# A change to a kernel

A Trainium2 kernel in Tile for eight cores. Each change is traced through the code before it is run; then its result is given, and at the end why.

## The inputs

From the reference program:

~~~python
D_MODEL = 1024
BATCH = 1
SEQ = 256
DEPTH = 2
D_MIX = D_MODEL
HG_HEADS = 4
HG_DK = 128
HG_DV = 128
HG_W = HG_HEADS * HG_DV
HG_CHUNK = 64
NSA_HEADS = 8
NSA_KV_HEADS = 2
NSA_DH = 64
NSA_G = NSA_HEADS // NSA_KV_HEADS
NSA_W = NSA_HEADS * NSA_DH
KV_W = NSA_KV_HEADS * NSA_DH
CMP_BLOCK = 32
CMP_STRIDE = 16
CMP_HIDDEN = 128
SLC_BLOCK = 64
SLC_TOPK = 16
SLC_Q_BLOCK = 64
WINDOW = 512
Q_BLOCK = 128
FORCE_SCORE = 1e4
ROPE_THETA = 500000.0
ROPE_DIM = NSA_DH // 4
PLE_DIM = 256
RMS_EPS = 1e-6
IN_SPLITS = (HG_W,) * 5 + (NSA_W,) + (KV_W,) * 6 + (3 * NSA_HEADS, NSA_W)
IN_COLS = 5 * HG_W + NSA_W + 6 * KV_W + 3 * NSA_HEADS + NSA_W
kernel_name = "hymba_hgrn2_nsa_trunk"
_drawn_inputs = setup_float32
def setup_float32(seed: int = 0) -> dict:
    key = jax.random.key(0)
    ks = jax.random.split(key, 16)
    n = jax.random.normal
    f32 = jnp.float32
    return {
        "x": n(ks[0], (BATCH, SEQ, D_MODEL), f32),
        "p": n(ks[1], (DEPTH, BATCH, SEQ, PLE_DIM), f32),
        "norm_g": 1.0 + 0.05 * n(ks[2], (DEPTH, D_MODEL), f32),
        "w_in": n(ks[3], (DEPTH, D_MODEL, IN_COLS), f32) * D_MODEL ** -0.5,
        "hgrn_lb": 0.5 * n(ks[4], (DEPTH, HG_HEADS * HG_DK), f32),
        "hgrn_onorm_g": 1.0 + 0.05 * n(ks[5], (DEPTH, HG_DV), f32),
        "nsa_qnorm_g": 1.0 + 0.05 * n(ks[6], (DEPTH, NSA_DH), f32),
        "nsa_knorm_g": 1.0 + 0.05 * n(ks[7], (DEPTH, 3, NSA_DH), f32),
        "cmp_pe": 0.1 * n(ks[8], (DEPTH, 2, CMP_BLOCK, NSA_DH), f32),
        "cmp_w1": n(ks[9], (DEPTH, 2, CMP_BLOCK * NSA_DH, CMP_HIDDEN), f32) * (CMP_BLOCK * NSA_DH) ** -0.5,
        "cmp_w2": n(ks[10], (DEPTH, 2, CMP_HIDDEN, NSA_DH), f32) * CMP_HIDDEN ** -0.5,
        "w_out": n(ks[11], (DEPTH, D_MIX, D_MODEL), f32) * (0.5 * D_MIX ** -0.5),
        "ple_norm_g": 1.0 + 0.05 * n(ks[12], (DEPTH, D_MODEL), f32),
        "w_pg": n(ks[13], (DEPTH, D_MODEL, D_MODEL), f32) * D_MODEL ** -0.5,
        "w_pp": n(ks[14], (DEPTH, PLE_DIM, D_MODEL), f32) * (0.5 * PLE_DIM ** -0.5),
    }
def setup_float32(seed=0):
    import zlib
    import numpy as np
    out = dict(_drawn_inputs(seed))
    spreads = {}
    factors = {'norm_g': 3.066,
     'hgrn_onorm_g': 7.117,
     'nsa_qnorm_g': 8.0,
     'nsa_knorm_g': 8.0,
     'cmp_pe': 7.868,
     'ple_norm_g': 24.582}
    for name, (base, spread) in spreads.items():
        noise = np.random.default_rng([zlib.crc32(name.encode()), seed]).standard_normal(out[name].shape)
        drawn = base * np.exp(spread * noise) if base else spread * noise
        out[name] = __import__('jax').numpy.asarray(drawn.astype(out[name].dtype))
    for name, factor in factors.items():
        out[name] = (out[name] * factor).astype(out[name].dtype)
    return out
def setup_inputs():
    return {k: jnp.asarray(v).astype(jnp.bfloat16) for k, v in setup_float32(0).items()}
~~~

## The kernel

This version passes the check below.

~~~python
import numpy as np
import concourse.bass as bass
from concourse import mybir
F32, BF, F16 = mybir.dt.float32, mybir.dt.bfloat16, mybir.dt.float16
AF = mybir.ActivationFunctionType
OP = mybir.AluOpType
AX = mybir.AxisListType
EPS = 1e-6
G8 = [list(range(8))]
ALL = ("core_a", "core_b", "hbm")
LEV = (1, 2, 4, 8, 16, 32)
def input_shard_spec():
    return {"p": (None, None, ALL, None)}
def bc(ap, axis, n):
    a = ap.unsqueeze(axis)
    s = list(a.shape)
    s[axis] = n
    return a.to_broadcast(s)
def custom(ap, off, dims):
    return bass.AP(tensor=ap.tensor, offset=ap.offset + off, ap=[list(ap.ap[0])] + [list(d) for d in dims])
def tables():
    i = np.arange(128)
    ident = np.eye(128, dtype=np.float32)
    lev = [ident]
    s = i[:, None]
    for h in LEV:
        j = np.arange(64)
        t = ((j // h) * 2 * h + h + j % h)[None, :]
        lev.append(((s // (2 * h) == t // (2 * h)) & ((s // h) % 2 == 0)).astype(np.float32))
    h16 = np.concatenate([ident, -ident] + lev, 1).astype(np.float16)
    tri = np.where(i[None, :] <= i[:, None], 0.0, -1e30).astype(np.float32)
    neg1 = np.concatenate([np.zeros((128, 128), np.float32), tri], 1)
    c = np.arange(16)
    q = np.arange(256)
    ok = (16 * c[None, :] + 31 <= q[:, None]) & (c[None, :] < 15)
    cn = np.where(ok, 0.0, -1e30).astype(np.float32)
    cn[:, 15] = -60000.0
    cneg = cn.reshape(2, 128, 16).transpose(1, 0, 2).reshape(128, 32)
    cnegT = np.zeros((128, 256), np.float32)
    cnegT[0:16] = cn.T
    b16 = np.concatenate([ident, neg1, tri.T, cneg, cnegT], 1).astype(mybir.dt.np(BF))
    pos = np.arange(256, dtype=np.float32)
    inv = (np.float32(500000.0) ** (-np.arange(0, 16, 2, dtype=np.float32) / np.float32(16))).astype(np.float32)
    ang = (pos[:, None] * inv[None, :]).astype(np.float32)
    co, si = np.cos(ang), np.sin(ang)
    C = np.concatenate([co, co], 1).reshape(2, 128, 16).transpose(1, 0, 2)
    S = np.concatenate([-si, si], 1).reshape(2, 128, 16).transpose(1, 0, 2)
    blk = (i[:, None] % 32 == i[None, :] % 32).astype(np.float32)
    f32 = np.concatenate([blk, C.reshape(128, 32), S.reshape(128, 32)], 1).astype(np.float32)
    return b16, h16, f32
def kernel(tc, ins, outs):
    nc = tc.nc
    V, A, P, T, SP = nc.vector, nc.scalar, nc.gpsimd, nc.tensor, nc.sync
    b16, h16, f32 = tables()
    tb = nc.inline_tensor(b16, name="tab_b")
    th = nc.inline_tensor(h16, name="tab_h")
    tf = nc.inline_tensor(f32, name="tab_f")
    with tc.sbuf_pool(name="sb", bufs=1) as sb, tc.psum_pool(name="ps", bufs=1) as ps, tc.manual_schedule():
        cnt = [0]
        def S(shape, dt=F32, tag=None):
            cnt[0] += 1
            return sb.tile(list(shape), dt, name=f"s{cnt[0]}", tag=tag or f"s{cnt[0]}")
        def B(i, shape=(128, 512), dt=F32):
            cnt[0] += 1
            return ps.tile(list(shape), dt, name=f"p{cnt[0]}", tag=f"b{i}")
        def mm(out, l, r, st=True, sp=True, tp=None):
            kw = {} if tp is None else {"tile_position": tp}
            return T.matmul(out, lhsT=l, rhs=r, start=st, stop=sp, skip_group_check=True, **kw)
        xs = S([128, 2, 1024], BF)
        X = ins["x"][0].rearrange("(t p) d -> p t d", p=128)
        SP.dma_start(out=xs[:, 0, :], in_=X[:, 0, :])
        A.dma_start(out=xs[:, 1, :], in_=X[:, 1, :])
        ch = S([128, 768], F16)
        A.dma_start(out=ch[:, 0:256], in_=th[:, 0:256])
        idh, nidh, m0 = ch[:, 0:128], ch[:, 128:256], ch[:, 256:384]
        masks = ch[:, 384:768].rearrange("p (l t) -> p l t", l=6)
        var = S([128, 2], F32)
        V.memset(var[:], 1.0)
        A.activation(var[:, 0:1], var[:, 1:2], AF.Square)
        mhalf = S([128, 2], F32)
        P.memset(mhalf[:], -0.5)
        pdm = S([128, 1], F32)
        P.memset(pdm[:], 1.0)
        P.tensor_tensor(pdm[:], pdm[:], mhalf[:, 0:1], OP.pow)
        rows = S([36, 128], BF)
        P.dma_start(out=rows[0:16, :], in_=ins["norm_g"][:, :].rearrange("l (k p) -> (l k) p", p=128))
        P.dma_start(out=rows[16:32, :], in_=ins["ple_norm_g"][:, :].rearrange("l (k p) -> (l k) p", p=128))
        P.dma_start(out=rows[32:34, :], in_=ins["hgrn_onorm_g"][:, :])
        gq = S([128, 2, 64], BF)
        P.dma_start(out=gq[:], in_=ins["nsa_qnorm_g"][:, :].unsqueeze(0).to_broadcast([128, 2, 64]))
        gk = S([128, 2, 192], BF)
        P.dma_start(out=gk[:], in_=ins["nsa_knorm_g"][:, :, :].rearrange("l b d -> l (b d)").unsqueeze(0).to_broadcast([128, 2, 192]))
        pidr = nc.partition_id()
        pid = pidr
        pe_s = S([128, 64], BF)
        P.dma_start(out=pe_s[:], in_=ins["cmp_pe"][:, :, :, :].rearrange("l k t d -> (l k t) d"))
        cw2 = S([128, 4, 64], BF)
        P.dma_start(out=cw2[:], in_=ins["cmp_w2"][:, :, :, :].rearrange("l k h d -> h (l k) d"))
        cb = S([128, 800], BF)
        cf = S([128, 192], F32)
        blk = cf[:, 0:128]
        ropC = cf[:, 128:160].rearrange("p (t c) -> p t c", t=2)
        ropS = cf[:, 160:192].rearrange("p (t c) -> p t c", t=2)
        idb, neg1, triT = cb[:, 0:128], cb[:, 128:384], cb[:, 384:512]
        tri = cb[:, 256:384]
        cneg = cb[:, 512:544].rearrange("p (t c) -> p t c", t=2)
        cnegT = cb[0:16, 544:800]
        junk = S([128, 1024], BF)
        for t in range(2):
            A.activation(junk[:], xs[:, t, :], AF.Square, scale=1.0 / 32, accum_out=var[:, t:t + 1])
        A.dma_start(out=cf[:], in_=tf[:, :])
        A.dma_start(out=cb[:], in_=tb[:, :])
        isN = SP.snap(pid // 4)
        r = SP.snap(pid % 4)
        r2 = SP.snap(r // 2)
        rN = SP.snap(isN * r)
        r2N = SP.snap(isN * r2)
        base = SP.snap((r - rN) * 128)
        wts = [S([128, 8, 664], BF) for _ in range(2)]
        def lin(h0, n0, per):
            return nc.s_assert_within(h0 + isN * (n0 - h0) + base + (rN if per == 128 else r2N) * per, 0, 4376 - per)
        ko = [SP.snap(lin(512 + 64 * j, 3328 + 256 * j, 64)) for j in range(2)]
        lbr = S([2, 128], BF)
        pend = []
        def ldma(dst, src):
            SP.dma_start(out=dst, in_=src)
            pend.append(dst)
            if len(pend) > 3:
                SP.keepalive_nop([SP.lower_ap(pend[-4])])
        of = {}
        def load_w(l):
            W = ins["w_in"][l].rearrange("(k p) n -> p k n", p=128)
            def ld(o, n, src):
                ldma(wts[l][:, :, o:o + n], W[:, :, bass.ds(src, n)])
            for j in range(2):
                ld(128 + 64 * j, 64, ko[j])
            if not of:
                of["q"] = SP.snap(lin(0, 2560, 128))
            ld(0, 128, of["q"])
            if "v" not in of:
                of["v"] = [SP.snap(lin(1024 + 64 * j, 3456 + 256 * j, 64)) for j in range(2)]
            for j in range(2):
                ld(256 + 64 * j, 64, of["v"][j])
            ldma(wts[l][:, :, 384:408], W[:, :, 3840:3864])
            if l == 0:
                SP.dma_start(out=lbr[:], in_=ins["hgrn_lb"][:, bass.ds(r * 128, 128)])
                SP.dma_start(out=ch[:, 256:768], in_=th[:, 256:768])
                of["c"] = [SP.snap(lin(1536 + 64 * j, 3072 + 128 * j, 64)) for j in range(2)]
                of["z"] = SP.snap(lin(2048, 3864, 128))
            for j in range(2):
                ld(408 + 64 * j, 64, of["c"][j])
            if l == 0:
                load_rest(0)
        def load_rest(l):
            W = ins["w_in"][l].rearrange("(k p) n -> p k n", p=128)
            def ldz():
                SP.dma_start(out=wts[l][:, :, 536:664], in_=W[:, :, bass.ds(of["z"], 128)])
            with tc.If(pidr < 4) as c:
                ldz()
            with c.Else():
                load_cw1(l)
                ldz()
        cw1 = [S([128, 32, 128], BF) for _ in range(2)]
        wo = [S([128, 1024], BF), S([128, 8, 1024], BF)]
        wg = [S([128, 8, 1024], BF) for _ in range(2)]
        wp = [S([128, 2, 1024], BF) for _ in range(2)]
        def load_cw1(l):
            for q in range(2):
                for kv in range(2):
                    W = ins["cmp_w1"][l, kv].rearrange("(t d) h -> d t h", d=64)
                    ldma(cw1[l][kv * 64:kv * 64 + 64, 16 * q:16 * q + 16], W[:, 16 * q:16 * q + 16])
        def load_big(dst, src, nk):
            W = src.rearrange("(k p) n -> p k n", p=128)
            for k in range(nk):
                ldma(dst[:, k, :], W[:, k, :])
        load_w(0)
        xo = S([128, 256], BF)
        for j in range(4):
            SP.dma_start(out=xo[32 * j:32 * j + 32, :], in_=ins["x"][0, bass.ds(pid * 32, 32), 256 * j:256 * j + 256])
        psb = S([32, 2, 256], BF)
        SP.dma_start(out=psb[:], in_=ins["p"][:, 0].rearrange("l t e -> t l e"))
        ldma(wo[0][:], ins["w_out"][0, bass.ds(pid * 128, 128), :])
        load_big(wp[0], ins["w_pp"][0], 2)
        load_big(wg[0], ins["w_pg"][0], 8)
        load_w(1)
        oneh = S([128, 128], F16)
        epsc = S([128, 1], F32)
        ones1 = S([128, 1], F32)
        o128 = S([128, 1], BF)
        KT = S([128, 2, 2, 256], F16)
        kcB = S([128, 2, 16], F16)
        VCB = S([64, 128], F16)
        P16 = S([128, 2, 2, 32], F16)
        ec = S([128, 2, 2, 16], F32)
        Vv = S([128, 2, 2, 65], F16)
        KC = [S([128, 288], F16) for _ in range(2)]
        jb = B(6, (128, 512))
        def warm(n, w=256):
            for _ in range(n):
                mm(jb[:, 0:w], ch[:, 0:128], ch[:, 0:w])
        dx = S([128, 2, 128], F16)
        hg0 = S([128, 8, 8, 32], F16)
        gcol = S([128, 34], F32)
        pt = B(7, (128, 34))
        V.memset(oneh[:], 1.0)
        V.memset(epsc[:], EPS)
        V.memset(ones1[:], 1.0)
        V.memset(o128[:], 1.0 / 128)
        V.memset(KT[:], 0.0)
        V.memset(kcB[:], 0.0)
        V.memset(VCB[:], 0.0)
        V.memset(P16[:], 0.0)
        V.memset(ec[:], 1e-30)
        V.memset(Vv[:], 1.0)
        vn = V.snap(pidr % 4 * 2)
        warm(6)
        xT = [[B(2 * t + i, (128, 4, 128)) for i in range(2)] for t in range(2)]
        vare = S([128, 2], F32)
        for t in range(2):
            V.tensor_scalar(vare[:, t:t + 1], var[:, t:t + 1], EPS, None, OP.add)
            P.tensor_tensor(vare[:, t:t + 1], vare[:, t:t + 1], mhalf[:, 0:1], OP.pow)
            V.tensor_scalar(dx[:, t, :], idh, vare[:, t:t + 1], None, OP.mult)
            if t == 0:
                mm(pt[:], rows[0:34, :], idh[0:34, 0:34])
                warm(2, 128)
                V.tensor_copy(gcol[:], pt[:])
            for k in range(8):
                mm(xT[t][k // 4][:, k % 4, :], xs[:, t, k * 128:k * 128 + 128], dx[:, t, :])
        for t in range(2):
            for i in range(2):
                if t == 0 and i == 1:
                    for k in range(4, 8):
                        A.activation(hg0[:, k, 0:4, :].rearrange("p r c -> p (r c)"), xT[0][1][:, k - 4, :], AF.Copy, scale=gcol[:, k:k + 1])
                else:
                    V.tensor_tensor(hg0[:, 4 * i:4 * i + 4, 4 * t:4 * t + 4, :].rearrange("p k r c -> p k (r c)"), xT[t][i][:], bc(gcol[:, 4 * i:4 * i + 4], 2, 128), OP.mult)
        def setup_late():
            pl = B(5, (128, 2), BF)
            T.transpose(pl[:], lbr[:], idb[0:2, 0:2])
            lbt = S([128, 2], F32)
            V.tensor_copy(lbt[:], pl[:])
            lbc = S([128, 4], F32)
            P.memset(lbc[:, 0:2], 0.5)
            dl = S([128, 1], F32)
            P.tensor_tensor(dl[:], lbt[:, 1:2], lbt[:, 0:1], OP.subtract)
            A.activation(dl[:], dl[:], AF.Tanh, scale=0.5)
            P.tensor_scalar(lbc[:, 3:4], dl[:], -0.25, 0.25, OP.mult, OP.add)
            P.tensor_scalar(lbc[:, 2:3], lbc[:, 3:4], -1.0, 1.0, OP.mult, OP.add)
            nb = S([128, 2], F32)
            P.tensor_scalar(nb[:, 0:1], lbc[:, 1:2], -1.0, None, OP.mult)
            P.tensor_scalar(nb[:, 1:2], lbc[:, 3:4], -1.0, None, OP.mult)
            return lbc, nb
        Gv = S([128, 2, 4, 64], F32)
        for l in range(2):
            P.tensor_scalar(Gv[:, l, 0:2, :], bc(gq[:, l, :], 1, 2), 0.125, None, OP.mult)
            P.tensor_copy(Gv[:, l, 2:4, :], gk[:, l, 64:192].rearrange("p (b d) -> p b d", b=2))
        gkc = S([16, 2, 64], F32)
        P.tensor_scalar(gkc[:], gk[0:16, :, 0:64], 0.5, None, OP.mult)
        gon4 = S([128, 2], F32)
        P.tensor_scalar(gon4[:], gcol[:, 32:34], 0.25, None, OP.mult)
        def pe_setup():
            pp_ = B(7, (128, 128), BF)
            T.transpose(pp_[0:64, :], pe_s[:], idb)
            for l in range(2):
                for kv in range(2):
                    A.activation(KC[l][kv * 64:kv * 64 + 64, 256:288], pp_[0:64, l * 64 + kv * 32:l * 64 + kv * 32 + 32], AF.Copy)
        lbs = []
        def odd(ap, h):
            return ap.rearrange("p (b two c) -> p b two c", two=2, c=h)[:, :, 1, :]
        def hgrn(l, hg, yT):
            w = wts[l]
            if l == 0:
                lbs.append(setup_late())
            lbc, nb = lbs[0]
            def hk(k):
                return hg[:, k].rearrange("p r c -> p (r c)")
            def ht(k, t):
                return hg[:, k, 4 * t:4 * t + 4].rearrange("p r c -> p (r c)")
            fq = B(0, (128, 2, 256))
            qp = B(1, (128, 256))
            for k in range(8):
                mm(fq[:, 0, :], w[:, k, 128:256], hk(k), k == 0, k == 7)
            for k in range(8):
                mm(qp[:], w[:, k, 0:128], hk(k), k == 0, k == 7)
            ft = S([128, 256], F32, "hft")
            A.activation(ft[:], fq[:, 0, :], AF.Tanh, scale=0.5)
            tot = S([128, 512], F32, "htot")
            QK = S([128, 2, 256], F16, "hqk")
            V.tensor_scalar(tot[:, 0:256], ft[:], lbc[:, 2 * l + 1:2 * l + 2], lbc[:, 2 * l:2 * l + 1], OP.mult, OP.add)
            A.activation(QK[:, 1, :], ft[:], AF.Identity, scale=nb[:, l:l + 1], bias=lbc[:, 2 * l + 1:2 * l + 2])
            V.tensor_tensor(QK[:, 0, :], qp[:], tot[:, 0:256], OP.mult)
            q0 = S([128, 256], F16, "hq0")
            A.activation(q0[:], qp[:], AF.Copy)
            offs = {}
            o, n, h = 0, 256, 1
            while h <= 64:
                offs[h] = o
                if h < 64:
                    P.tensor_tensor(tot[:, o + n:o + n + n // 2], tot[:, o:o + n:2], tot[:, o + 1:o + n:2], OP.mult)
                o, n, h = o + n, n // 2, h * 2
            vp = B(4, (128, 2, 128))
            v = S([128, 2, 128], F16, "hv")
            def vproj(t):
                for k in range(8):
                    mm(vp[:, t, :], ht(k, t), w[:, k, 256:384], k == 0, k == 7)
            gz = B(5, (128, 2, 256))
            fill = [(j, k) for j in (1, 0) for k in range(8)]
            def gzproj(n):
                for _ in range(n):
                    if fill:
                        j, k = fill.pop(0)
                        mm(gz[:, j, :], w[:, k, 408 + j * 128:536 + j * 128], hk(k), k == 0, k == 7)
            gm0 = S([128, 2, 128], F16, "hgm0")
            gm = S([128, 6, 2, 64], F16, "hgm")
            gm7 = S([64, 2, 64], F16, "hgm7")
            gm8 = S([128, 128], F16, "hgm8")
            def gmat(i, n=64):
                return B(2 + i % 2, (128, 2, n))
            def update(h):
                nb_ = 256 // (2 * h)
                dst = custom(QK[:], h, [[256 - h, 2], [2 * h, nb_], [1, h]])
                mul = custom(tot[:], offs[h], [[1, 2], [2, nb_], [0, h]])
                V.tensor_tensor(dst, dst, mul, OP.mult)
            def G(i, h):
                g = gmat(i)
                for t in range(2):
                    mm(g[:, t, :].rearrange("p (b c) -> p b c", c=h), QK[:, 1, t * 128:t * 128 + 128], odd(QK[:, 0, t * 128:t * 128 + 128], h))
                return g
            oT = B(7, (128, 256))
            def PV(i, h):
                for t in range(2):
                    mm(odd(oT[:, t * 128:t * 128 + 128], h), v[:, t, :], gm[:, i, t, :].rearrange("p (b c) -> p b c", c=h), False, False)
            vproj(0)
            g0 = gmat(0, 128)
            g = G(1, 1)
            for t in range(2):
                mm(g0[:, t, :], QK[:, 1, t * 128:t * 128 + 128], q0[:, t * 128:t * 128 + 128])
            vproj(1)
            A.activation(v[:], vp[:], AF.Copy)
            update(1)
            V.tensor_tensor(gm0[:], g0[:], bc(m0, 1, 2), OP.mult)
            z16 = S([128, 256], F32, "hz")
            tz = S([128, 2, 256], F32, "htz")
            for i in range(6):
                h = LEV[i]
                gn = G(i + 2, 2 * h)
                V.tensor_tensor(gm[:, i], g[:], bc(masks[:, i, :], 1, 2), OP.mult)
                if i < 4:
                    gzproj(4)
                if i == 1:
                    A.activation(z16[:], gz[:, 1, :], AF.Copy, scale=gon4[:, l:l + 1])
                if i == 3:
                    A.activation(tz[:], gz[:], AF.Tanh, scale=0.5)
                    A.activation(tz[:], tz[:], AF.Identity, bias=ones1[:])
                    P.tensor_tensor(z16[:], tz[:, 1, :], z16[:], OP.mult)
                    P.tensor_tensor(z16[:], tz[:, 0, :], z16[:], OP.mult)
                if i == 0:
                    for t in range(2):
                        mm(oT[:, t * 128:t * 128 + 128], v[:, t, :], gm0[:, t, :], t == 0, False)
                else:
                    PV(i - 1, LEV[i - 1])
                update(2 * h)
                g = gn
            A.activation(gm7[:], g[0:64], AF.Copy)
            gx = B(0, (128, 128))
            mm(gx[:], QK[:, 1, 0:128], QK[:, 0, 128:256])
            A.activation(gm8[:], gx[:], AF.Copy)
            PV(5, 32)
            for t in range(2):
                mm(odd(oT[:, t * 128:t * 128 + 128], 64)[:, 0, :], v[0:64, t, :], gm7[:, t, :], False, t == 0)
            mm(oT[:, 128:256], v[:, 0, :], gm8[:], False, True)
            sq = S([128, 256], BF, "hsq")
            A.activation(sq[:], oT[:], AF.Square)
            y1 = S([128, 256], F32, "hy1")
            V.tensor_tensor(y1[:], oT[:], z16[:], OP.mult)
            vq = B(2, (128, 2))
            for t in range(2):
                mm(vq[:, t:t + 1], sq[:, t * 128:t * 128 + 128], o128[:])
            ro = S([128, 2], F32, "hro")
            V.tensor_scalar(ro[:], vq[:], EPS, None, OP.add)
            P.tensor_tensor(ro[:], ro[:], mhalf[:], OP.pow)
            dg = S([128, 2, 128], F16, "hdg")
            for t in range(2):
                V.tensor_scalar(dg[:, t, :], idh, ro[:, t:t + 1], None, OP.mult)
            vr = B(3, (128, 256))
            mm(vr[:], oneh[:], dg[:].rearrange("p t q -> p (t q)"))
            V.tensor_tensor(yT[:].rearrange("p s t -> p (s t)"), y1[:], vr[:], OP.mult)
        def nsa(l, hg, yT):
            w = wts[l]
            def hk(k):
                return hg[:, k].rearrange("p r c -> p (r c)")
            def ht(k, t):
                return hg[:, k, 4 * t:4 * t + 4].rearrange("p r c -> p (r c)")
            dmy = S([128, 1], F32, "ndmy")
            A.activation(dmy[:], epsc[:], AF.Tanh)
            tk = [B(t, (128, 408)) for t in range(2)]
            czs, hh_, kps = [], [], []
            usq = S([128, 2, 4, 64], F32, "nusq")
            rs = S([128, 2, 4], F32, "nrs")
            UG = S([128, 2, 4, 64], F16, "nug")
            t1 = S([128, 2, 4, 16], F32, "nt1")
            t2 = S([128, 2, 4, 16], F32, "nt2")
            NR = S([128, 2, 6, 64], F16, "nNR")
            QT = S([128, 2, 256], F16, "nqt")
            gtf = S([128, 2, 24], F32, "ngtf")
            gt = S([128, 2, 6], F32, "ngt")
            def proj(t, a, b):
                for k in range(8):
                    mm(tk[t][:, a:b], ht(k, t), w[:, k, a:b], k == 0, k == 7)
            def czproj(bank):
                cz = B(bank, (128, 256))
                for k in range(8):
                    mm(cz[:], w[:, k, 408:536], hk(k), k == 0, k == 7)
                A.activation(KC[l][:, 0:256], cz[:], AF.Copy)
            def s1(t):
                A.activation(usq[:, t].rearrange("p v d -> p (v d)"), tk[t][:, 0:256], AF.Square, scale=0.125)
                V.tensor_tensor(UG[:, t], tk[t][:, 0:256].rearrange("p (v d) -> p v d", v=4), Gv[:, l], OP.mult)
            def s2(t):
                V.tensor_reduce(rs[:, t], usq[:, t], AX.X, OP.add)
                V.tensor_scalar(rs[:, t], rs[:, t], EPS, None, OP.add)
                swp = custom(UG[:, t], 8, [[64, 4], [-8, 2], [1, 8]])
                sa = (t2[:, t].rearrange("p v (a b) -> p v a b", a=2), swp, bc(ropS[:, t, :].rearrange("p (a b) -> p a b", a=2), 1, 4), OP.mult)
                if t == 0:
                    P.tensor_tensor(*sa)
                P.tensor_tensor(rs[:, t], rs[:, t], bc(mhalf[:, 0], 1, 4), OP.pow)
                return sa
            def s3(t, sa):
                V.tensor_tensor(t1[:, t], UG[:, t, :, 0:16], bc(ropC[:, t, :], 1, 4), OP.mult)
                if t == 1:
                    V.tensor_tensor(*sa)
                V.tensor_tensor(t1[:, t], t1[:, t], t2[:, t], OP.add)
                V.tensor_tensor(NR[:, t, 2:6, 16:64], UG[:, t, :, 16:64], bc(rs[:, t], 2, 48), OP.mult)
                V.tensor_tensor(NR[:, t, 2:6, 0:16], t1[:, t], bc(rs[:, t], 2, 16), OP.mult)
                (P if t else V).tensor_tensor(NR[:, t, 0:2], UG[:, t, 0:2, :], bc(rs[:, t, 0:2], 2, 64), OP.mult)
            def vgate(t):
                A.activation(Vv[:, t, :, 0:64], tk[t][:, 256:384].rearrange("p (b d) -> p b d", b=2), AF.Copy)
                A.activation(gtf[:, t], tk[t][:, 384:408], AF.Tanh, scale=0.5)
            kT, qT = [None] * 2, [None] * 2
            def trans(t):
                kT[t] = B(4 - 2 * t, (128, 2, 128))
                qT[t] = B(5 - t, (128, 2, 128))
                for hh in range(2):
                    for b in range(2):
                        mm(kT[t][hh * 64:hh * 64 + 64, b, :], NR[:, t, 4 + b, :], idh, tp=(0, hh * 64))
                mm(qT[t][:, 0, :], NR[:, t, 2:4, :].rearrange("p v d -> p (v d)"), idh)
                mm(qT[t][:, 1, :], NR[:, t, 0:2, :].rearrange("p v d -> p (v d)"), idh)
            def evac_k(t):
                for hh in range(2):
                    sl = slice(hh * 64, hh * 64 + 64)
                    A.activation(KT[sl, :, hh, t * 128:t * 128 + 128], kT[t][sl], AF.Copy)
            def conv(a, b):
                if a == 0:
                    hh_.extend([B(3, (128, 17)), B(7, (128, 17))])
                for j in range(a, b):
                    for kv in range(2):
                        sl = slice(kv * 64, kv * 64 + 64)
                        mm(hh_[kv][:], cw1[l][sl, j, :], KC[l][sl, j:j + 257:16], j == 0, j == 31)
            hc = S([128, 2, 17], F32, "nhc")
            ub = S([128, 2, 15], F32, "nub")
            ut = S([128, 2, 15], F32, "nut")
            hs = S([128, 2, 15], F16, "nhs")
            ksq = S([16, 64], F32, "nksq")
            kss = S([16, 1], F32, "nkss")
            kc1 = S([16, 64], F32, "nkc1")
            kcn = S([16, 64], F16, "nkcn")
            tz = S([128, 256], F32, "ntz")
            zz = S([128, 256], F32, "nzz")
            mx = S([128, 2, 4], F32, "nmx")
            dN = S([128, 2, 4, 128], F16, "ndN")
            mc = S([128, 2, 2], F32, "nmc")
            dcm = S([128, 2, 2], F32, "ndcm")
            PTC = S([64, 256], F16, "nPTC")
            den = S([128, 2, 4], F32, "nden")
            ow = S([128, 2, 4, 64], F16, "now")
            PT = [S([128, 4, 128], F16, f"nPT{i}") for i in range(3)]
            def hidden():
                for kv in range(2):
                    A.activation(hc[:, kv, :], hh_[kv][:], AF.Copy)
                eng = V if l == 0 else P
                eng.tensor_tensor(ub[:], hc[:, :, 0:15], bc(hc[:, :, 16], 2, 15), OP.add)
            def hidden2():
                A.activation(ut[:], ub[:], AF.Tanh, scale=0.5)
            def hidden3():
                V.scalar_tensor_tensor(hs[:], ut[:], 1.0, ub[:], OP.add, OP.mult)
            def kproj():
                kp = B(7, (128, 128))
                mm(kp[0:15, 0:64], hs[:, 0, :], cw2[:, 2 * l, :])
                mm(kp[0:15, 64:128], hs[:, 1, :], cw2[:, 2 * l + 1, :])
                mm(kp[32:47, 64:128], hs[:, 1, :], cw2[:, 2 * l + 1, :], tp=(0, 32))
                kps.append(kp)
            def kstat():
                kp = kps[0]
                A.activation(ksq[0:15], kp[0:15, 0:64], AF.Square, scale=1.0 / 16, accum_out=kss[0:15])
            def kstat2():
                kp = kps[0]
                (V if l == 0 else P).tensor_scalar(kss[0:15], kss[0:15], EPS, None, OP.add)
                P.tensor_tensor(kss[0:15], kss[0:15], mhalf[0:15, 0:1], OP.pow)
                A.activation(VCB[0:15, 0:64], kp[0:15, 64:128], AF.Copy, scale=0.5)
                A.activation(VCB[32:47, 64:128], kp[32:47, 64:128], AF.Copy, scale=0.5)
            def knorm():
                V.scalar_tensor_tensor(kcn[0:15], kps[0][0:15, 0:64], kss[0:15], gkc[0:15, l, :], OP.mult, OP.mult)
            def ktrans():
                kcT = B(7, (128, 16))
                for hh in range(2):
                    mm(kcT[hh * 64:hh * 64 + 64, 0:15], kcn[0:15], idh[0:15, 0:15], tp=(0, hh * 64))
                for hh in range(2):
                    sl = slice(hh * 64, hh * 64 + 64)
                    if l == 0:
                        V.tensor_copy(kcB[sl, hh, 0:15], kcT[sl, 0:15])
                    else:
                        A.activation(kcB[sl, hh, 0:15], kcT[sl, 0:15], AF.Copy)
            def cscore():
                Sc = B(7, (128, 2, 2, 16))
                for t in range(2):
                    mm(Sc[:, t], idb, bc(cneg[:, t], 1, 2), t == 0, False)
                    mm(Sc[:, t], QT[:, 1, t * 128:t * 128 + 128], kcB[:], False, True)
                V.tensor_reduce(mc[:], Sc[:], AX.X, OP.max)
                V.tensor_tensor(ec[:, :, :, 0:15], Sc[:, :, :, 0:15], bc(mc[:], 3, 15), OP.subtract)
                A.activation(ec[:, :, :, 0:15], ec[:, :, :, 0:15], AF.Exp)
            def cweight():
                V.tensor_reduce(dcm[:], ec[:], AX.X, OP.add)
                V.reciprocal(dcm[:], dcm[:])
                V.tensor_tensor(dcm[:], gt[:, :, 0:2], dcm[:], OP.mult)
                V.tensor_tensor(P16[:, :, :, 0:15], ec[:, :, :, 0:15], bc(dcm[:], 3, 15), OP.mult)
            def ctrans():
                pc = B(7, (64, 2, 128))
                for t in range(2):
                    mm(pc[:, t], P16[:, t].rearrange("p h c -> p (h c)"), idh)
                A.activation(PTC[:], pc[:].rearrange("p t q -> p (t q)"), AF.Copy)
            def gates():
                V.tensor_scalar(gt[:].rearrange("p t (b h) -> p t b h", b=3), gtf[:].rearrange("p t (b e) -> p t b e", b=3)[:, :, :, bass.ds(vn, 2)], 1.0, None, OP.add)
            def norm(t):
                V.reciprocal(den[:, t], om[t][:, :, 64])
                V.tensor_tensor(den[:, t], gt[:, t, 2:6], den[:, t], OP.mult)
                V.tensor_tensor(ow[:, t], om[t][:, :, 0:64], bc(den[:, t], 2, 64), OP.mult)
            def zproj(bank):
                nz = B(bank, (128, 256))
                for k in range(8):
                    mm(nz[:], w[:, k, 536:664], hk(k), k == 0, k == 7)
                A.activation(tz[:], nz[:], AF.Tanh, scale=0.5)
                A.activation(zz[:], nz[:], AF.Copy)
            def zpool():
                P.tensor_scalar(tz[:], tz[:], 1.0, None, OP.add)
                P.tensor_tensor(zz[:], tz[:], zz[:], OP.mult)
            proj(0, 0, 256)
            s1(0)
            sa0 = s2(0)
            proj(1, 0, 256)
            proj(0, 256, 408)
            s1(1)
            sa1 = s2(1)
            s3(0, sa0)
            proj(1, 256, 408)
            if l == 0:
                pe_setup()
            else:
                czproj(2)
            vgate(0)
            trans(0)
            evac_k(0)
            A.activation(QT[:, :, 0:128], qT[0][:], AF.Copy)
            vgate(1)
            s3(1, sa1)
            S0 = B(5, (128, 4, 128))
            if l == 0:
                czproj(7)
            else:
                conv(0, 14)
            mm(S0[:], idb, bc(tri, 1, 4), True, False)
            for b in range(2):
                mm(S0[:, 2 * b:2 * b + 2, :], QT[:, 0, 0:128], KT[:, b, :, 0:128], False, b == 1)
            trans(1)
            evac_k(1)
            V.tensor_reduce(mx[:, 0, :], S0[:], AX.X, OP.max)
            P.tensor_tensor(dN[:, 0, 0:2, :], bc(nidh, 1, 2), bc(mx[:, 0, 0:2], 2, 128), OP.mult)
            V.tensor_copy(QT[:, :, 128:256], qT[1][:])
            S1 = [B(b, (128, 2, 256)) for b in range(2)]
            for b in range(2):
                mm(S1[b][:], idb, bc(neg1, 1, 2), True, False)
            if l == 1:
                conv(14, 32)
                hidden()
            for b in range(2):
                mm(S1[b][:], QT[:, 0, 128:256], KT[:, b], False, True)
            V.tensor_reduce(mx[:, 1, 0:2], S1[0][:], AX.X, OP.max)
            A.activation(dN[:, 0, 2, :], nidh, AF.Copy, scale=mx[:, 0, 2:3])
            if l == 1:
                hidden2()
                hidden3()
            A.activation(dN[:, 0, 3, :], nidh, AF.Copy, scale=mx[:, 0, 3:4])
            V.tensor_reduce(mx[:, 1, 2:4], S1[1][:], AX.X, OP.max)
            for j in range(4):
                V.tensor_scalar(dN[:, 1, j, :], nidh, mx[:, 1, j:j + 1], None, OP.mult)
            ST = [B(2, (128, 4, 128)), B(3, (128, 4, 128)), B(4, (128, 4, 128))]
            def smm(i):
                kt, qt = ((0, 0), (0, 1), (1, 1))[i]
                if kt == qt:
                    mm(ST[i][:], idb, bc(triT, 1, 4), True, False)
                for j in range(4):
                    mm(ST[i][:, j, :], KT[:, j // 2, j % 2, kt * 128:kt * 128 + 128], QT[:, 0, qt * 128:qt * 128 + 128], kt != qt and j == 0, False)
            def expo(i):
                mm(ST[i][:], oneh[:], dN[:, 1 if i else 0], False, True)
                A.activation(PT[i][:], ST[i][:], AF.Exp)
            om = [B(5, (128, 4, 65)), B(4, (128, 4, 65))]
            yps = B(2, (128, 256))
            def om0():
                for j in range(4):
                    mm(om[0][:, j, :], PT[0][:, j, :], Vv[:, 0, j // 2, :], j == 0, True)
            def om1():
                for j in range(4):
                    mm(om[1][:, j, :], PT[1][:, j, :], Vv[:, 0, j // 2, :], j == 0, False)
                for j in range(4):
                    mm(om[1][:, j, :], PT[2][:, j, :], Vv[:, 1, j // 2, :], False, True)
            def ymm(t):
                sl = slice(t * 128, t * 128 + 128)
                for b in range(2):
                    mm(yps[:, sl], ow[:, t, 2 * b:2 * b + 2, :].rearrange("p h d -> p (h d)"), idh, t == 0 and b == 0, False)
            gates()
            smm(0)
            expo(0)
            smm(1)
            smm(2)
            if l == 1:
                kproj()
                kstat()
                kstat2()
                zproj(0)
                expo(1)
                knorm()
                zpool()
                om0()
                expo(2)
                ktrans()
                norm(0)
                cscore()
                om1()
                ymm(0)
                cweight()
                ctrans()
                norm(1)
                ymm(1)
            else:
                warm(3)
                expo(1)
                om0()
                conv(0, 32)
                norm(0)
                hidden()
                hidden2()
                hidden3()
                expo(2)
                kproj()
                kstat()
                kstat2()
                zproj(0)
                om1()
                knorm()
                ktrans()
                zpool()
                cscore()
                norm(1)
                ymm(0)
                ymm(1)
                warm(2)
                cweight()
                ctrans()
            warm(1)
            mm(yps[:], VCB[:], PTC[:], False, True)
            for t in range(2):
                sl = slice(t * 128, t * 128 + 128)
                V.scalar_tensor_tensor(yT[:].rearrange("p s t -> p (s t)")[:, sl], yps[:, sl], 0.25, zz[:, sl], OP.mult, OP.mult)
        def exchange(dst, src, pattern, **kw):
            with tc.collective(replica_groups=G8, shared_outs=[dst], sems=1) as cc:
                (s,) = cc.sems
                n = cc.remote_dma_broadcast_einops(dst, src, remote_sem=s, **{kw.get("kind", "repeat"): pattern})
                cc.wait_inc(s, n, acquire=[dst])
        def ctile(j):
            return slice(32 * j, 32 * j + 32)
        def colmm(bank, lhs, rhs, n):
            o = B(bank, (128, 256))
            for k in range(n):
                for j in range(4):
                    mm(o[ctile(j), :], lhs(k), rhs(k, j), k == 0, k == n - 1, tp=(0, 32 * j))
            return o
        def var_of(x, scale):
            vs = S([128, 1], F32)
            A.activation(junk[:, 0:256], x, AF.Square, scale=1.0 / 32, accum_out=vs[:])
            q = B(3, (128, 1))
            mm(q[:], blk, vs[:])
            v_ = S([128, 1], F32)
            V.tensor_scalar(v_[:], q[:], EPS, scale, OP.add, OP.mult if scale else OP.bypass)
            P.tensor_tensor(v_[:], v_[:], mhalf[:, 0:1], OP.pow)
            return v_
        def gains(o):
            return gcol[:, o:o + 8].rearrange("p (g f) -> p f g", f=2).unsqueeze(3).to_broadcast([128, 2, 4, 32])
        hg = hg0
        hres = xo
        for l in range(2):
            yT = S([128, 8, 32], F16)
            with tc.If(pidr < 4) as c:
                hgrn(l, hg, yT)
            with c.Else():
                nsa(l, hg, yT)
            if l == 0:
                hpart = S([128, 8, 256], F16)
                for c4 in range(4):
                    pb = B(c4, (128, 2, 256))
                    for s2 in range(2):
                        for j in range(4):
                            mm(pb[ctile(j), s2, :], yT[:, 2 * c4 + s2, :], wo[0][:, 256 * j:256 * j + 256], tp=(0, 32 * j))
                    if c4 % 2:
                        A.activation(hpart[:, 2 * c4:2 * c4 + 2, :], pb[:], AF.Copy)
                    else:
                        V.tensor_copy(hpart[:, 2 * c4:2 * c4 + 2, :], pb[:])
                hrec = S([128, 8, 256], F16)
                exchange(hrec[:], hpart[:], "R p S f -> S p R f", kind="rearrange")
                SP.keepalive_nop([SP.lower_ap(hrec[:, 0, 0:1])])
                load_rest(1)
            else:
                hrec = S([128, 8, 32], F16)
                exchange(hrec[:], yT[:], "R p S f -> S p R f", kind="rearrange")
            dmt = S([128, 1], F32)
            A.activation(dmt[:], epsc[:], AF.Tanh)
            ppt = B(4, (128, 2, 32), BF)
            for e in range(2):
                T.transpose(ppt[:, e, :], psb[:, l, e * 128:e * 128 + 128], idb[0:32, 0:32])
            pT = S([128, 2, 32], BF)
            V.tensor_copy(pT[:], ppt[:])
            pq = colmm(5, lambda k: pT[:, k, :], lambda k, j: wp[l][:, k, 256 * j:256 * j + 256], 2)
            pph = S([128, 256], F32)
            A.activation(pph[:], pq[:], AF.Copy, scale=0.5)
            hpp = S([128, 256], F32)
            P.tensor_tensor(hpp[:], pph[:], hres[:], OP.add)
            warm(7, 512)
            if l == 0:
                po = B(0, (128, 256))
                for k in range(8):
                    mm(po[:], idh, hrec[:, k, :], k == 0, k == 7)
            else:
                po = colmm(0, lambda k: hrec[:, k, :], lambda k, j: wo[1][:, k, 256 * j:256 * j + 256], 8)
            h16 = S([128, 256], F16)
            V.tensor_tensor(h16[:], po[:], hres[:], OP.add)
            eT = B(1, (128, 2, 128), F16)
            for f in range(2):
                T.transpose(eT[:, f, :], h16[:, f * 128:f * 128 + 128], idh)
            hT = S([128, 2, 4, 32], F16)
            V.tensor_tensor(hT[:], eT[:].rearrange("p f (g c) -> p f g c", g=4), gains(16 + 8 * l), OP.mult)
            hp = S([128, 256], F32)
            V.tensor_tensor(hp[:], po[:], hpp[:], OP.add)
            rh = var_of(h16[:], 4.0)
            pg = colmm(2, lambda k: hT[:, k % 2, k // 2, :], lambda k, j: wg[l][:, k, 256 * j:256 * j + 256], 8)
            gg = S([128, 256], F32)
            A.activation(gg[:], pg[:], AF.Tanh, scale=rh[:])
            V.tensor_tensor(gg[:], gg[:], pph[:], OP.mult)
            if l == 0:
                h2 = S([128, 256], F16)
                V.tensor_tensor(h2[:], gg[:], hp[:], OP.add)
                warm(5, 512)
                hg = S([128, 8, 8, 32], F16)
                hn = S([128, 4, 2, 32], F16)
                rn = var_of(h2[:], None)
                h2f = S([128, 256], F32)
                dn = S([128, 128], F16)
                V.tensor_scalar(dn[:], idh, rn[:], None, OP.mult)
                warm(3, 512)
                e2 = B(1, (128, 2, 128))
                for f in range(2):
                    mm(e2[:, f, :], h2[:, f * 128:f * 128 + 128], dn[:])
                V.tensor_tensor(hn[:].rearrange("p g f c -> p f g c"), e2[:].rearrange("p f (g c) -> p f g c", g=4), gains(8), OP.mult)
                warm(7, 512)
                exchange(hg[:], hn[:].rearrange("p g f c -> p (g f) c"), "R p k c -> S p k R c")
                P.tensor_tensor(h2f[:], gg[:], hp[:], OP.add)
                hres = h2f
                SP.keepalive_nop([SP.lower_ap(hg[:, 0, 0, 0:1])])
                load_big(wo[1], ins["w_out"][1], 8)
                load_big(wp[1], ins["w_pp"][1], 2)
                load_big(wg[1], ins["w_pg"][1], 8)
            else:
                of = S([128, 256], BF)
                V.tensor_tensor(of[:], gg[:], hp[:], OP.add)
                fin = S([128, 8, 256], BF)
                exchange(fin[:], of[:], "R p f -> S p R f")
                for j in range(4):
                    eng = SP if j % 2 == 0 else A
                    eng.dma_start(out=outs[0][0].rearrange("(r t) d -> t r d", t=32)[:, :, 256 * j:256 * j + 256], in_=fin[ctile(j)])
~~~

## The check

Each version is built for the chip and then run in the instruction-level simulator with its race detector on. The run must end, and the outputs must be finite and agree with the reference within bounds. A version can fail by a data race, a semaphore race, a deadlock, NaN or inf, wrong values, a read of memory that it has not written, or a refusal by the build. The simulator fills memory that was never written with NaN and refuses most reads of bytes that still belong to an earlier tile. Tile gives a tile its slot at its first write; tiles of one tag take their slots in the order in which the code first writes them, while other ready work may be reordered; a deadlock over slots is found when the kernel is built.

## Change 1, to the kernel above

~~~diff
--- before.py
+++ after.py
@@ -504,10 +504,7 @@
                     mm(kcT[hh * 64:hh * 64 + 64, 0:15], kcn[0:15], idh[0:15, 0:15], tp=(0, hh * 64))
                 for hh in range(2):
                     sl = slice(hh * 64, hh * 64 + 64)
-                    if l == 0:
-                        V.tensor_copy(kcB[sl, hh, 0:15], kcT[sl, 0:15])
-                    else:
-                        A.activation(kcB[sl, hh, 0:15], kcT[sl, 0:15], AF.Copy)
+                    V.tensor_copy(kcB[sl, hh, 0:15], kcT[sl, 0:15])
             def cscore():
                 Sc = B(7, (128, 2, 2, 16))
                 for t in range(2):
@@ -532,12 +529,15 @@
                 V.reciprocal(den[:, t], om[t][:, :, 64])
                 V.tensor_tensor(den[:, t], gt[:, t, 2:6], den[:, t], OP.mult)
                 V.tensor_tensor(ow[:, t], om[t][:, :, 0:64], bc(den[:, t], 2, 64), OP.mult)
-            def zproj(bank):
-                nz = B(bank, (128, 256))
-                for k in range(8):
-                    mm(nz[:], w[:, k, 536:664], hk(k), k == 0, k == 7)
-                A.activation(tz[:], nz[:], AF.Tanh, scale=0.5)
-                A.activation(zz[:], nz[:], AF.Copy)
+            nzs = [None]
+            def zproj(a, b):
+                if a == 0:
+                    nzs[0] = B(0, (128, 256))
+                for k in range(a, b):
+                    mm(nzs[0][:], w[:, k, 536:664], hk(k), k == 0, k == 7)
+            def zact():
+                A.activation(tz[:], nzs[0][:], AF.Tanh, scale=0.5)
+                A.activation(zz[:], nzs[0][:], AF.Copy)
             def zpool():
                 P.tensor_scalar(tz[:], tz[:], 1.0, None, OP.add)
                 P.tensor_tensor(zz[:], tz[:], zz[:], OP.mult)
@@ -545,26 +545,29 @@
             s1(0)
             sa0 = s2(0)
             proj(1, 0, 256)
+            s1(1)
+            if l == 1:
+                czproj(2)
             proj(0, 256, 408)
-            s1(1)
             sa1 = s2(1)
             s3(0, sa0)
             proj(1, 256, 408)
             if l == 0:
                 pe_setup()
-            else:
-                czproj(2)
             vgate(0)
+            if l == 1:
+                vgate(1)
             trans(0)
             evac_k(0)
             A.activation(QT[:, :, 0:128], qT[0][:], AF.Copy)
-            vgate(1)
+            if l == 0:
+                vgate(1)
             s3(1, sa1)
             S0 = B(5, (128, 4, 128))
             if l == 0:
                 czproj(7)
             else:
-                conv(0, 14)
+                conv(0, 20)
             mm(S0[:], idb, bc(tri, 1, 4), True, False)
             for b in range(2):
                 mm(S0[:, 2 * b:2 * b + 2, :], QT[:, 0, 0:128], KT[:, b, :, 0:128], False, b == 1)
@@ -577,7 +580,7 @@
             for b in range(2):
                 mm(S1[b][:], idb, bc(neg1, 1, 2), True, False)
             if l == 1:
-                conv(14, 32)
+                conv(20, 32)
                 hidden()
             for b in range(2):
                 mm(S1[b][:], QT[:, 0, 128:256], KT[:, b], False, True)
@@ -614,22 +617,23 @@
                 sl = slice(t * 128, t * 128 + 128)
                 for b in range(2):
                     mm(yps[:, sl], ow[:, t, 2 * b:2 * b + 2, :].rearrange("p h d -> p (h d)"), idh, t == 0 and b == 0, False)
-            gates()
             smm(0)
-            expo(0)
-            smm(1)
-            smm(2)
             if l == 1:
                 kproj()
                 kstat()
+                expo(0)
+                smm(1)
+                smm(2)
                 kstat2()
-                zproj(0)
+                zproj(0, 8)
                 expo(1)
-                knorm()
-                zpool()
                 om0()
                 expo(2)
+                knorm()
                 ktrans()
+                zact()
+                zpool()
+                gates()
                 norm(0)
                 cscore()
                 om1()
@@ -639,27 +643,33 @@
                 norm(1)
                 ymm(1)
             else:
-                warm(3)
+                expo(0)
+                smm(1)
+                smm(2)
+                conv(0, 16)
                 expo(1)
-                om0()
-                conv(0, 32)
-                norm(0)
+                conv(16, 32)
                 hidden()
                 hidden2()
                 hidden3()
+                gates()
+                om0()
+                norm(0)
                 expo(2)
+                zproj(0, 4)
                 kproj()
                 kstat()
                 kstat2()
-                zproj(0)
                 om1()
+                norm(1)
+                zproj(4, 8)
                 knorm()
                 ktrans()
+                zact()
                 zpool()
-                cscore()
-                norm(1)
                 ymm(0)
                 ymm(1)
+                cscore()
                 warm(2)
                 cweight()
                 ctrans()
@@ -757,17 +767,20 @@
                 warm(5, 512)
                 hg = S([128, 8, 8, 32], F16)
                 hn = S([128, 4, 2, 32], F16)
-                rn = var_of(h2[:], None)
+                with tc.collective(replica_groups=G8, shared_outs=[hg[:]], sems=1) as cc:
+                    (sem,) = cc.sems
+                    n = cc.remote_dma_broadcast_einops(hg[:], hn[:].rearrange("p g f c -> p (g f) c"), remote_sem=sem, repeat="R p k c -> S p k R c")
+                    rn = var_of(h2[:], None)
+                    dn = S([128, 128], F16)
+                    V.tensor_scalar(dn[:], idh, rn[:], None, OP.mult)
+                    warm(3, 512)
+                    e2 = B(1, (128, 2, 128))
+                    for f in range(2):
+                        mm(e2[:, f, :], h2[:, f * 128:f * 128 + 128], dn[:])
+                    V.tensor_tensor(hn[:].rearrange("p g f c -> p f g c"), e2[:].rearrange("p f (g c) -> p f g c", g=4), gains(8), OP.mult)
+                    warm(7, 512)
+                    cc.wait_inc(sem, n, acquire=[hg[:]])
                 h2f = S([128, 256], F32)
-                dn = S([128, 128], F16)
-                V.tensor_scalar(dn[:], idh, rn[:], None, OP.mult)
-                warm(3, 512)
-                e2 = B(1, (128, 2, 128))
-                for f in range(2):
-                    mm(e2[:, f, :], h2[:, f * 128:f * 128 + 128], dn[:])
-                V.tensor_tensor(hn[:].rearrange("p g f c -> p f g c"), e2[:].rearrange("p f (g c) -> p f g c", g=4), gains(8), OP.mult)
-                warm(7, 512)
-                exchange(hg[:], hn[:].rearrange("p g f c -> p (g f) c"), "R p k c -> S p k R c")
                 P.tensor_tensor(h2f[:], gg[:], hp[:], OP.add)
                 hres = h2f
                 SP.keepalive_nop([SP.lower_ap(hg[:, 0, 0, 0:1])])
~~~

### Trace

1. The hunks in order.
 - `ktrans`: the copy of `kcT` (bank 7) into `kcB` uses `V.tensor_copy` for both layers.
 - `zproj(bank)` becomes `zproj(a, b)` with `nzs[0] = B(0, ...)`, and its two activations move to `zact()`.
 - `nsa` opening: `s1(1)` and, for l == 1, `czproj(2)` and `vgate(1)` move earlier. The conv split changes from 14 to 20.
 - Tail for l == 1: `gates`, `kproj`, `kstat`, `knorm` and `zact` are reordered (banks 0, 2, 3, 4, 5, 7).
 - Tail for l == 0: `conv(0, 16)` lands between `smm(2)` and `expo(1)`, and `conv(16, 32)` after `expo(1)`. `gates`, `om0`, the zproj halves, `norm(1)` and `cscore` move (banks 0, 2, 3, 4, 5, 7).
 - Second exchange: the `exchange` call is opened up, and `remote_dma_broadcast_einops` now stands before the code that writes `hn`.

2. `ktrans` copy. VectorE reads one PSUM input and writes f16 to SBUF, which is legal. `kcB[sl, hh, 0:15]` keeps its shape. `cscore` reads `kcB` afterwards in both layers. Closed.

3. `zproj` split. For a = 0, b = 8 (l == 1), k runs 0 to 7 with start at 0 and stop at 7. For l == 0, `zproj(0, 4)` runs k = 0..3 with start at k = 0, and `zproj(4, 8)` runs k = 4..7 with stop at k = 7. Does another start clear bank 0 in between? Between the halves the matmuls are `kproj` (bank 7) and `om1` (bank 4), so bank 0's written-bits survive. The previous bank 0 tile is `S1[0]`, last read by `V.tensor_reduce(mx[:, 1, 0:2], S1[0][:], ...)`, which is earlier in the code. `zact` follows `zproj(4, 8)`, and `zpool` follows `zact`. Closed.

4. Opening for l == 1. `czproj(2)` takes bank 2. Its earlier user, `pg = colmm(2, ...)`, was read by the Tanh into `gg` in layer 0. `KC[l][:, 0:256]` is written before `conv(0, 20)`. `KC[1][:, 256:288]` comes from `pe_setup` in layer 0. `vgate(1)` reads `tk[1][:, 256:408]`, written by `proj(1, 256, 408)` above it. `trans(1)` takes bank 2 for `kT[1]` after `cz` has been read. `conv(0, 20)` then `conv(20, 32)` covers j = 0..31, with start at 0 and stop at 31. Closed.

5. Tail for l == 1, bank by bank.
 - Bank 7: `hh_[1]` is read in `hidden()` before `kproj` writes `kp`. `kp` is last read by `knorm`, before `ktrans` writes `kcT`. `kcT` is read before `Sc`, and `Sc` before `pc`.
 - Bank 3: `hh_[0]` is read in `hidden()` before `smm(1)` first writes `ST[1]`.
 - Bank 4: `qT[1]` is copied before `smm(2)`. `ST[2]` is read in `expo(2)` before `om1`.
 - Bank 2: `kT[1]` is evacuated before `smm(0)`. `ST[0]` is read in `expo(0)` before `ymm(0)`.
 - Bank 5: `S0` is reduced before `om0`.
 - `gt` is written by `gates()` before `norm(0)` and `cweight()`.
 This branch is consistent in code order.

6. Tail for l == 0, the same walk. The printed order is `smm(0)`, `expo(0)`, `smm(1)`, `smm(2)`, `conv(0, 16)`, `expo(1)`, `conv(16, 32)`, `hidden()`. The tiles are `ST = [B(2, ...), B(3, ...), B(4, ...)]`, and in conv `hh_.extend([B(3, (128, 17)), B(7, (128, 17))])`. The pool has `bufs=1`, so tag `b3` has one slot.
 - `smm(1)` first writes `ST[1]`, which takes the `b3` slot. It issues four matmuls into it.
 - `conv(0, 16)`, at j = 0, kv = 0, executes `mm(hh_[0][:], cw1[l][sl, 0, :], ...)`, the first write of another `b3` tile. It needs `ST[1]` released.
 - `ST[1]` is released after its last accessor. That is in `expo(1)`: `mm(ST[1][:], oneh[:], dN[:, 1], False, True)` and then `A.activation(PT[1][:], ST[1][:], AF.Exp)`. Both stand after `conv(0, 16)` in the code.

7. Can the closing matmul of `ST[1]` go ahead of the conv? Both are TensorE instructions. The whole body is traced under `tc.manual_schedule()`, whose name and the hand interleaving say that the written order is kept. The Trainium skill's TensorE page states that matmuls start and complete in program order and that only LDWEIGHTS is pulled ahead, so the engine itself cannot let the later matmul overtake.
 The cycle is: the conv's first matmul waits for the slot, the slot waits for the Exp on ScalarE, the Exp waits for the `expo(1)` matmul, and that matmul is behind the conv on TensorE. In the old order `expo(1)` stood before `conv(0, 32)`, so `ST[1]` was free. If the scheduler did move ready work past a blocked instruction, `expo(1)` (its operands `dN[:, 1]` and `oneh` being ready) could go first and the cycle would dissolve. The printed lines do not define `manual_schedule`.

8. Rest of the l == 0 tail. Bank 7 for `hh_[1]`: the earlier `cz` was read in `czproj`, so it is free. `hidden()` reads both `hh_` tiles before `kproj`. `om1` on bank 4 comes after `expo(2)`. `norm(1)` follows `om1` and `gates()`. `ymm(0)` writes `yps` on bank 2 after `expo(0)`. `cscore` on bank 7 comes after `ktrans` has read `kcT`. `PTC` is ready before the final `mm(yps[:], VCB[:], PTC[:], ...)`. Closed apart from step 6.

9. The second exchange. `hn = S([128, 4, 2, 32], F16)` is followed by `n = cc.remote_dma_broadcast_einops(hg[:], hn[:]..., ...)`. The first writer of `hn`, `V.tensor_tensor(hn[:]..., e2[:]..., gains(8), OP.mult)`, comes several lines later. If the call issues the send where it stands, the send reads bytes that nothing wrote, and the write becomes a write-after-read behind it. If the call only prepares the send and `wait_inc` fires it, the data are in place by then. The helper `exchange` has the two calls back to back, so it does not tell which. The body of the call is not shown. This is a serious second suspicion, of kind G.

10. Other points there. `e2 = B(1, ...)` comes after `eT` has been read. `var_of` uses bank 3 and `junk` as before. `h2f` and the `keepalive_nop` stay after the wait. Closed.

11. Weighing. Two faults stand. The slot cycle on tag `b3` in the l == 0 branch of `nsa` depends only on code order being kept under `manual_schedule`, and it would be found while the kernel is built. The early read of `hn` would show at the run, or not at all if the send is deferred. The build comes first, so the forecast is a deadlock: `conv(0, 16)` waits for the bank 3 slot that `ST[1]` holds until `expo(1)`, queued behind it.

Verdict before the run: it deadlocks (chance of passing: 20 in 100).

### Result

The version deadlocked.

~~~text
concourse.bass_interp.DeadlockException: Deadlock detected!
Tile p136_728 (needed by I-730, InstMatmult from kernel.py::68) is waiting for a slot of tag 'b3' of pool 'ps' (bufs=1); all of that tag's slots are held by p131_707.
If the tiles on a line above must be live at the same time, raise bufs= for their tag or give some of them another tag.
Core 0, ins I-731, InstMatmult from kernel.py::68 deadlocked waiting for instruction I-730, InstMatmult from kernel.py::68 to start in instruction I-731
Core 0, ins I-732, InstMatmult from kernel.py::68 deadlocked waiting for instruction I-731, InstMatmult from kernel.py::68 to start in instruction I-732
~~~

## Trying a fix

Step 6 found it: `p131_707`, which is `ST[1]`, holds `b3` while I-730, the first matmul of `conv(0, 16)`, waits to write `p136_728`, which is `hh_[0]`. Layer 0 needs another bank there; bank 1 is idle. Step 9's early send of `hn` is mended too: `wait_inc` fires nothing.

~~~diff
--- before.py
+++ after.py
@@ -450,5 +450,5 @@
             def conv(a, b):
                 if a == 0:
-                    hh_.extend([B(3, (128, 17)), B(7, (128, 17))])
+                    hh_.extend([B(3 if l else 1, (128, 17)), B(7, (128, 17))])
                 for j in range(a, b):
                     for kv in range(2):
@@ -770,5 +770,4 @@
                 with tc.collective(replica_groups=G8, shared_outs=[hg[:]], sems=1) as cc:
                     (sem,) = cc.sems
-                    n = cc.remote_dma_broadcast_einops(hg[:], hn[:].rearrange("p g f c -> p (g f) c"), remote_sem=sem, repeat="R p k c -> S p k R c")
                     rn = var_of(h2[:], None)
                     dn = S([128, 128], F16)
@@ -780,4 +779,5 @@
                     V.tensor_tensor(hn[:].rearrange("p g f c -> p f g c"), e2[:].rearrange("p f (g c) -> p f g c", g=4), gains(8), OP.mult)
                     warm(7, 512)
+                    n = cc.remote_dma_broadcast_einops(hg[:], hn[:].rearrange("p g f c -> p (g f) c"), remote_sem=sem, repeat="R p k c -> S p k R c")
                     cc.wait_inc(sem, n, acquire=[hg[:]])
                 h2f = S([128, 256], F32)
~~~

In layer 0 `S1[1]` leaves bank 1 at the reduction into `mx[:, 1, 2:4]`, before `conv(0, 16)`, and `hidden()` frees it before `pb` (c4 = 1). Layer 1 keeps bank 3, since its conv straddles `S1[1]`. The send now follows the write of `hn`. The remaining risk is the computation left inside the collective block, whose rules the printed lines do not give; the reordered tails recount cleanly by bank. Chance of passing: 80 in 100.

The patched version passed the check.

The run confirms that bank 1 for layer 0's `hh_[0]` cures the deadlock; the patched version was not run on a chip. The conv still stands between `smm(2)` and `expo(1)`, so that interleaving is kept. The moved send was not tested alone: that the original place was a fault is not proven, since the body of `cc.remote_dma_broadcast_einops` is not shown. The patch gives up that early place. No other place to mend shows.

## Why change 1 failed

A tile's first write waits for the last use of the tile that holds its slot, so under `tc.manual_schedule()` with one slot per tag neither that use nor anything it waits for may stand behind the waiting instruction on its engine. Here the last use is the Exp on ScalarE, and the matmul it waits for, the one in `expo(1)`, stands behind the conv on TensorE. The rule comes from the message: all slots of the tag are held. Before the change both tiles were on bank 3 too, but `expo(1)` stood before `conv(0, 32)`. In layer 1, `hidden()` reads `hh_[0]` before `smm(1)`.

On a chip. The build stops while the instructions are being ordered, so no program exists and nothing reaches a chip.

The trace in hindsight. The forecast was right, and step 6 decided it. Step 7 rested partly on a guess, that `manual_schedule` keeps the written order, since "The printed lines do not define `manual_schedule`"; the result settles that the scheduler did not move `expo(1)` past the blocked conv. Step 9's doubt, the broadcast standing before the write of `hn`, stays open: the first build stopped earlier, and the patched version has the send behind that write. Of its two readings, the one in which `wait_inc` fires the send falls away, because `wait_inc` by default executes nothing.

To carry over. When work is reordered under `tc.manual_schedule()` with `bufs=1` tags, check for each tile's first write, separately in every branch, that neither the last use of the previous tile of the same tag nor anything which that use waits for depends on this write or is queued behind it on its engine. For a tile that is used within one branch only, or only outside the branches, a last use written earlier in the code is the simple way to be sure.
